# A change to a kernel

A Trainium2 kernel in raw Bass. Each change is traced through the code before it is run; then its result is given, and at the end why.

## The inputs

From the reference program:

~~~python
D_MODEL = 1024
BATCH = 1
SEQ = 1024
DEPTH = 1
PLE_DIM = 256
GRID_W = 64
H_DIFF = 4
DH_DIFF = 64
DV_DIFF = 2 * DH_DIFF
H_NA = 8
DH_NA = 64
WIN_R = 8
WIN_C = 16
N_BUCKETS = 32
MAX_DIST = 128
Q_BLOCK = 128
W_A = H_DIFF * DV_DIFF
W_B = H_NA * DH_NA
D_MIX = W_A + W_B
SPLITS = (
    2 * H_DIFF * DH_DIFF,
    2 * H_DIFF * DH_DIFF,
    W_A,
    W_A,
    W_B,
    W_B,
    W_B,
    W_B,
)
D_IN = sum(SPLITS)
EPS = 1e-6
NEG = -1e30
_first_inputs = first_inputs
_narrow_inputs = first_inputs
DEPTH_2 = 2
HEAD_DIM = 64
MIX_WIDTH = D_MODEL
N_HEADS_DIL = (MIX_WIDTH // 2) // HEAD_DIM
DIL_CONFIGS = ((128, 1), (512, 4), (2048, 16))
N_HEADS_MLA = (MIX_WIDTH // 2) // HEAD_DIM
MLA_NOPE = HEAD_DIM
MLA_ROPE = HEAD_DIM // 2
MLA_V = HEAD_DIM
Q_LORA = D_MODEL // 4
KV_LORA = D_MODEL // 8
D_FF = 4 * D_MODEL
ROPE_THETA = 10000.0
NEG_INF = -1e30
IN_SPLITS = (N_HEADS_DIL * HEAD_DIM, N_HEADS_DIL * HEAD_DIM, N_HEADS_DIL * HEAD_DIM, Q_LORA, KV_LORA, MLA_ROPE)
def setup_inputs(seed=0):
    out = dict(first_inputs(seed))
    for name, value in second_inputs(seed + 1).items():
        if name != "x":
            out[name + "_2"] = value
    return out
def setup_inputs(seed=0):
    import zlib
    import numpy as np
    out = dict(_drawn_inputs(seed))
    spreads = {}
    factors = {'b_mod_2': 8.0,
     'g_norm_mix_2': 8.0,
     'w_in_2': 2.918,
     'g_q_dil_2': 8.0,
     'g_k_dil_2': 8.0,
     'g_cq_2': 8.0,
     'w_q_up_2': 8.0,
     'g_ckv_2': 8.0,
     'w_kv_up_2': 4.89,
     'g_q_nope_2': 8.0,
     'g_q_rope_2': 8.0,
     'g_k_nope_2': 8.0,
     'g_k_rope_2': 8.0,
     'w_out_2': 2.904,
     'g_norm_mlp_2': 8.0}
    for name, (base, spread) in spreads.items():
        noise = np.random.default_rng([zlib.crc32(name.encode()), seed]).standard_normal(out[name].shape)
        drawn = base * np.exp(spread * noise) if base else spread * noise
        out[name] = jnp.asarray(drawn.astype(out[name].dtype))
    for name, factor in factors.items():
        out[name] = (out[name] * factor).astype(out[name].dtype)
    return out
~~~

## The kernel

This version passes the check below. Parts that the changes do not touch are left out, as marked.

~~~python
import math
from contextlib import ExitStack
import numpy as np
import concourse.bass as bass
from concourse import mybir
F32 = mybir.dt.float32
F32R = mybir.dt.float32r
I32 = mybir.dt.int32
ALU = mybir.AluOpType
ACT = mybir.ActivationFunctionType
AX_X = mybir.AxisListType.X
P = 128
S = 1024
D = 1024
T = S // P
KC = D // P
DEPTH_2 = 2
EPS = 1e-6
NEG = -1e30
CREDIT = 4
# ... lines 21 to 38 left out
NOPE, ROPE, DQ = 64, 32, 96
Q_LORA, KV_LORA = 256, 128
C4 = Q_LORA + KV_LORA + ROPE
D_FF = 4 * D
HID = 256
MLP_STEPS = D_FF // HID
DIL_CONFIGS = ((128, 1), (512, 4), (2048, 16))
PIECE = 1024
RAW_SLOTS, W_SLOTS = 3, 6
N_IN1, N_OUT, N_GATE = 32, 8, 10
ST_SLOTS = 3
EARLY = 4
FIRST_PIECES = N_IN1 + N_OUT + N_GATE
# ... lines 52 to 65 left out
    L, k = divmod(n - FIRST_PIECES, LAYER_PIECES)
# ... lines 67 to 69 left out
def scaled(n):
    return scaled_before(n + 1) > scaled_before(n)
# ... lines 72 to 74 left out
    L, k = divmod(n - FIRST_PIECES, LAYER_PIECES)
    return n - N_UP * L - min(max(k - N_LAT, 0), N_UP)
def t5_bucket(rel):
    half, exact = N_BUCKETS // 2, N_BUCKETS // 4
# ... lines 79 to 110 left out
def build_program(nc, A, out):
# ... lines 112 to 126 left out
    with ExitStack() as ctx:
# ... lines 128 to 131 left out
        ident = sb("ident", [P, P])
        mhalf = sb("mhalf", [P, 16])
# ... lines 134 to 143 left out
        ABC = sb("ABC", [P, DEPTH_2, 4, KC])
        BM = sb("BM", [P, DEPTH_2, 6 * KC])
# ... lines 146 to 148 left out
        SCOL = sb("SCOL", [P, DEPTH_2, 8])
        ss = sb("ss", [P, 2, 16])
        rs = sb("rs", [P, 2, 16])
# ... lines 152 to 155 left out
        ss1 = sb("ss1", [P, T])
        rs1 = sb("rs1", [P, T])
        c1 = ExitStack()
        X = sb("X", [P, T, D], c=c1)
        c1.close()
        c1 = ExitStack()
        Y = sb("Y", [P, T, D], c=c1)
# ... lines 163 to 175 left out
        XTh, XTl = sb("XTh", [P, KC, S], F32R, c2), sb("XTl", [P, KC, S], F32R, c2)
# ... lines 177 to 180 left out
        XN = sb("XN", [P, 4, D], c=c3)
        NF = sb("NF", [P, 2, 512], c=c3)
# ... lines 183 to 206 left out
        G2 = sb("G2", [P, 2, 512], c=c3)
# ... lines 208 to 210 left out
        MT = sb("MT", [P, 2, 512], c=c3)
# ... lines 212 to 245 left out
        ND = sb("ND", [P, T, DIL_KEYS], c=c2)
# ... lines 247 to 263 left out
        posf = sb("posf", [P, T], c=c2)
# ... lines 265 to 273 left out
        ps = ctx.enter_context(nc.psum_tensor("ps", [P, 8, 512], F32))
        passed = sem("passed")
        started, out_stored = sem("started"), sem("out_stored")
        done = {k: sem(f"stage_done_{k}") for k in ("sp", "act", "dve", "pool", "pe")}
# ... lines 278 to 280 left out
        def sems(stage, names):
# ... lines 282 to 289 stand in the diff
        diff_loop = sems("diff", "used full max exp tr pta ptb pv out comb sq rs")
        heads_all = sems("heads", "full max exp tr hi lo vhi vlo ot ot_copied back out")
        loads = "ld0 ld1 vld0 vld1 pos"
        AT = {"diff": {**diff_loop, **sems("diff", "ld0 ld1")}, "na": {**heads_all, **sems("na", loads + " bias")},
              "dil": {**heads_all, **sems("dil", loads + " bias qc nd0 nd1 nd2")}, "mla": {**heads_all, **sems("mla", loads)}}
# ... lines 295 to 300 stand in the diff
        loop_sems = [s for d in (diff_loop, mlp_loop) for s in d.values()]
        block = ctx.enter_context(nc.Block())
        STAGES_1 = 6
# ... lines 304 to 315 stand in the diff
                e.wait_ge(w_ready, n - RAW_SLOTS + 1)
# ... lines 317 to 330 left out
        def w_split_high(e, n, guarded=True):
# ... lines 332 to 337 left out
            e.activation(w_high(n), w_raw(n), ACT.Copy).then_inc(w_rounded, 1)
        def w_scale(e, n):
            e.wait_ge(w_loaded[n % RAW_SLOTS], 16 * (n // RAW_SLOTS) + 16)
# ... lines 341 to 347 stand in the diff
        def w_split_low(e, n):
            if scaled(n):
# ... lines 350 to 357 stand in the diff
                    w_load(who.e, n)
                if who.key == "act":
                    w_split_high(who.e, n)
                if who.key == "pool":
                    w_split_low(who.e, n)
        def ahead(first):
            return 5 if first == N_IN1 + N_OUT else EARLY
        class Plan:
            def __init__(self, first, count, spans):
                self.due, step = {}, -1
                begin = {n: a for p0, p1, a, z in spans for n in range(p0, p1)}
                released = {ring_place(n): z for p0, p1, a, z in spans for n in range(p0, p1) if up_piece(n) is None}
                for n in range(first + ahead(first), first + count):
                    step = max(min(step + 1, begin[n] - 1), step)
                    if up_piece(n) is not None:
                        step = max(step, 3)
                    if up_piece(n) is None:
                        step = max(step, released.get(ring_place(n) - W_SLOTS, 0))
                    self.due[n] = step
# ... lines 377 to 380 left out
        def dense(e, bank, xcols, cell, width, K=KC, hi=None, lo=None, first=False, last=False):
            hi, lo = hi if hi is not None else XTh, lo if lo is not None else XTl
            j = None
            for kc in range(K):
# ... lines 385 to 393 left out
                if last and kc < K - 1 and cell(kc + 1)[0] != n:
                    j.then_inc(w_used, 1)
            return j
# ... lines 397 to 498 stand in the diff
                self.s, self.L, self.kinds, self.tiles, self.plan = PJ[name], L, kinds, tiles, plan
                self.nt = len(tiles)
# ... lines 501 to 525 left out
        def proj_pe(who, pj):
            e, s, L = who.e, pj.s, pj.L
            def transposes(n):
                kd, m = pj.kinds[pj.tiles[n][0]], pj.tr[n]
# ... lines 530 to 535 stand in the diff
            for n in range(pj.nt + 2):
                if n < pj.nt:
# ... lines 538 to 543 left out
                    if n >= 4:
                        e.wait_ge(s["free"], L * pj.nt + n - 3)
                    last = t == T - 1 and not kd["needs_latents"]
                    dense(e, ps[:, n % 4, 0:kd["w"]], tok(t), kd["cell"], kd["w"], K=kd["K"], hi=kd["hi"], lo=kd["lo"],
# ... lines 548 to 557 stand in the diff
                    pj.mod.fold(e, (n - MOD_LAG - 9) // KC)
# ... lines 559 to 562 left out
        def proj_act(who, pj):
            e, s, L = who.e, pj.s, pj.L
            def high(n):
                t = pj.tiles[n][1]
                kd, m = pj.kinds[pj.tiles[n][0]], pj.tr[n]
                e.wait_ge(s["tr"], L * pj.ntr + m + 1)
                if m >= ST_SLOTS:
                    e.wait_ge(stored(s, m), L * 64 * uses(pj.ntr, m) + 64 * (m // ST_SLOTS))
                for q, (r, c0, c1) in enumerate(kd["parts"]):
                    i = e.activation(kd["hi_dst"](t, m, q), ps[0:r, 4 + m % pj.banks, c0:c1], ACT.Copy, scale=kd["scale"](q))
                i.then_inc(s["hi"], 1)
# ... lines 574 to 625 left out
            def low(n):
                t = pj.tiles[n][1]
                kd, m = pj.kinds[pj.tiles[n][0]], pj.tr[n]
                e.wait_ge(s["hi"], L * pj.ntr + m + 1)
                for q, (r, c0, c1) in enumerate(kd["parts"]):
                    j = e.scalar_tensor_tensor(kd["lo_dst"](t, m, q), ps[0:r, 4 + m % pj.banks, c0:c1], kd["scale"](q),
                                               kd["hi_dst"](t, m, q).bitcast(F32), ALU.mult, ALU.subtract)
                j.then_inc(s["lo"], 1)
# ... lines 634 to 674 left out
                e.tensor_tensor(rs[:, m % 2, 0:g1], ss[:, m % 2, 0:g1], mhalf[:, 0:g1], ALU.pow).then_inc(s["rs"], 1)
# ... lines 676 to 710 left out
        def qk_kind(dst, gain, first, by_head=False):
# ... lines 712 to 727 left out
            def __init__(self, name, L, i, heads_per, iters, run=None):
                self.s, self.L, self.i = AT[name], L, i
                self.own_heads = (L * iters + i) * heads_per
                L = L if run is None else run
                self.n = heads_per * T
                self.hp = heads_per
                self.units = (L * iters + i) * self.n
                self.heads = (L * iters + i) * heads_per
                self.own_units = self.own_heads * T
                self.heads0 = i * heads_per
# ... lines 738 to 773 left out
        def head_loaded(e, a, h, amount):
            e.wait_ge((a.s["ld0"], a.s["ld1"])[h % 2], (a.own_heads + h - h % 2) * (amount // 2) + amount)
            e.sem_inc(passed, 1)
# ... lines 777 to 784 stand in the diff
                for q in loop_sems:
                    e.sem_inc(q, CREDIT)
                e.sem_inc(started, 1)
            e.wait_ge(started, 1)
            load_x(who)
# ... lines 790 to 821 stand in the diff
                         qk_kind(KA_d, LC[:, L, 17:18], qkv0 + 4), mq_kind(L, 1, up0 + 1), v_kind("v", VA_d, qkv0 + 8),
# ... lines 823 to 828 left out
# ... lines 829 to 846 stand in the diff
        def proj(who, pj):
            if who.key == "sp":
                proj_sp(who, pj)
# ... lines 850 to 853 left out
            if who.key == "dve":
# ... lines 855 to 865 stand in the diff
                who.e.sem_inc(passed, 1)
# ... lines 867 to 1086 left out
                def squares(u):
                    e.wait_ge(s["pv"], a.c(u + 1))
                    e.wait_ge(s["rs"], a.c(u - 1))
                    e.activation(SQ3[:], ps[:, 6 + u % 2, 0:P], ACT.Square, scale=2.0 ** -40, accum_out=ss[:, 0, u % 2:u % 2 + 1]).then_inc(s["sq"], 1)
# ... lines 1091 to 1113 left out
                    e.tensor_tensor(rs[:, 0, c], rs[:, 1, c], ss[:, 1, c], ALU.mult).then_inc(s["rs"], 1)
# ... lines 1115 to 1118 left out
            def __init__(self, kind, run, nth):
                self.kind, self.s = kind, AT[kind]
                self.u0, self.g0, self.h0 = nth * N_UNITS, nth * N_GROUPS, nth * 8
                self.run, self.own = run, run * N_UNITS
                self.PTh, self.PTl, self.VS, self.VHL, self.OT = {
                    "na": (PTnh, PTnl, VSn, VHLn, OTn), "dil": (PTdh, PTdl, VSd, VHLd, OTd),
                    "mla": (PTmh, PTml, VSm, VHLm, OTm)}[kind]
                self.loads = {"na": 7, "dil": 5, "mla": 4}[kind]
                self.v_loads = {"na": 2, "dil": 3, "mla": 1}[kind]
                self.ycol = 0 if kind == "dil" else 512
# ... lines 1129 to 1133 left out
            def __init__(self, u):
                self.g = u % T // 4
                t = u % T
                self.first = na_tiles(t)[0] - 2 * self.g
                self.flat, self.width, self.nat, self.back = 0, NA_KEYS, 0, 768
                self.keys = [(slice(NA_START[t] * GRID_W, NA_START[t] * GRID_W + 512), 0),
                             (slice(NA_START[t] * GRID_W + 512, NA_START[t] * GRID_W + NA_KEYS), 512)]
                self.rest = [(slice(512, NA_KEYS), 0)]
                self.rest_rows = P
# ... lines 1143 to 1256 left out
            def high(u):
                G, r = divmod(u, 4)
                at = band(a, u)
                if r == 0:
                    ge(e, s["ot"], a.g0 + G - 1)
                c = slice(r * P, r * P + P)
                n = len(at.rest)
                e.wait_ge(s["tr"], 2 * (a.u0 + u) + 1)
                e.activation(a.PTh[:, G % 2, at.first:at.first + 4, c], ps[:, 4 + u % 2, :].rearrange("p (k q) -> p k q", q=P),
                             ACT.Copy).then_inc(s["hi"], 1)
                e.wait_ge(s["tr"], 2 * (a.u0 + u) + 2)
                rows = slice(0, at.rest_rows)
                e.activation(a.PTh[rows, G % 2, at.first + 4:at.first + 4 + n, c],
                             ps[rows, 7, 0:n * P].rearrange("p (k q) -> p k q", q=P), ACT.Copy).then_inc(s["hi"], 1)
# ... lines 1271 to 1517 left out
            def high(u):
                G, r = divmod(u, 4)
                if r == 0:
                    ge(e, s["ot"], a.g0 + G - 1)
                for b in range(2):
                    e.wait_ge(s["tr"], 2 * (a.u0 + u) + 1 + b)
                    e.activation(a.PTh[:, G % 2, 4 * b:4 * b + 4, r * P:r * P + P],
                                 ps[:, 4 + b, :].rearrange("p (k q) -> p k q", q=P), ACT.Copy).then_inc(s["hi"], 1)
# ... lines 1526 to 1552 left out
            def low(u):
                G, r = divmod(u, 4)
                for b in range(2):
                    e.wait_ge(s["hi"], 2 * (a.u0 + u) + 1 + b)
                    at = (slice(None), G % 2, slice(4 * b, 4 * b + 4), slice(r * P, r * P + P))
                    e.tensor_tensor(a.PTl[at], ps[:, 4 + b, :].rearrange("p (k q) -> p k q", q=P),
                                    a.PTh[at].bitcast(F32), ALU.subtract).then_inc(s["lo"], 1)
# ... lines 1560 to 1609 left out
        def distance_tables(who):
# ... lines 1611 to 1633 left out
            if who.key == "act":
                e.wait_ge(s["posf"], 1)
                for t in range(T):
# ... lines 1637 to 1640 left out
                    j.then_inc(s["abs"], 1)
        def dil_attention(who, L):
            e, key, s = who.e, who.key, AT["dil"]
# ... lines 1644 to 1650 stand in the diff
            if key == "sp":
                for slot in range(2):
                    e.dma_start(KMh[NOPE:DQ, slot, :].bitcast(F32), KR_d[0]).then_inc(s["pos"], 16)
# ... lines 1654 to 1657 left out
        def out_product(who, s, L, first, gated, turned):
            e, key = who.e, who.key
            n_t = 2 * T
            if key == "sp":
# ... lines 1662 to 1665 left out
                else:
                    e.dma_start(X[:], X_d.rearrange("t p d -> p t d")).then_inc(s["ld"], 16)
                    e.wait_ge(MD[L]["gst"], 32)
# ... lines 1669 to 1680 stand in the diff
                    j, t = divmod(n, T)
# ... lines 1682 to 1685 left out
                    dense(e, ps[:, n % 8, :], tok(t), in_cell(first + 4 * j, 2, 512), 512, first=(t == 0),
                          last=(t == T - 1)).then_inc(s["full"], 1)
                    if n in (0, 1):
# ... lines 1689 to 1694 stand in the diff
                for n in range(n_t):
# ... lines 1696 to 1698 left out
                    if gated is None:
                        e.tensor_tensor(X[:, t, c], ps[:, n % 8, :], X[:, t, c], ALU.add).then_inc(s["upd"], 1)
# ... lines 1701 to 1707 stand in the diff
                for k in range(2):
# ... lines 1709 to 1715 left out
            if key == "pool":
                for k in range(2):
                    e.wait_ge(s["th"], k + 1)
                    e.tensor_tensor(PLl[:, k, :], PR[:], PLh[:, k, :].bitcast(F32), ALU.subtract).then_inc(s["add"], 1)
# ... lines 1720 to 1732 stand in the diff
                    p0 = first + 5 * j
# ... lines 1734 to 1740 left out
                    dense(e, ps[:, 2 * (n % 4) + 1, :], tok(t), in_cell(p0 + 4, 2, 512), 512, K=2, hi=PLh, lo=PLl,
                          first=(t == 0)).then_inc(s["full"], 1)
                    if n in (0, 1):
# ... lines 1744 to 1757 stand in the diff
                    c = slice(j * 512, j * 512 + 512)
                    e.wait_ge(s["th"], 2 + n + 1)
                    e.drain()
                    e.tensor_scalar(G2[:, 1, :], G2[:, 0, :], 0.5, 0.5, ALU.mult, ALU.add)
# ... lines 1762 to 1768 stand in the diff
            def loaded(self, i):
                return self.s[f"ld{i % self.slots}"]
            def load(self, e, i):
                v, kc = divmod(i, KC)
# ... lines 1773 to 1776 left out
            def add(self, e, i):
                v, kc = divmod(i, KC)
                e.wait_ge(self.loaded(i), 16 * (i // self.slots) + 16)
                to, w, c = self.sums[:, v % 2, :], self.weights[:, i % self.slots, :], cact[:, kc:kc + 1]
# ... lines 1781 to 1858 left out
        def mkv_kind(L, half, piece):
# ... lines 1860 to 1865 left out
            return dict(kind="mkv", w=512, K=1, cell=lambda kc: (piece, 512 * half), hi=CKh, lo=CKl, needs_latents=True,
                        groups=[(0, 4, NOPE, 0)], step=128, nsum=4, eps=3, tr=[(P * b, 64) for b in range(4)],
# ... lines 1868 to 1876 left out
        def mlp_step(who, L, n0, step, turned):
            e, key, s = who.e, who.key, ML
# ... lines 1879 to 1885 stand in the diff
                        for n in (n0 + 4 + 2 * half, n0 + 5 + 2 * half):
# ... lines 1887 to 1902 left out
            if key == "pe":
                for half in range(2):
                    if mod and half == 1 and step >= 2 and step % 2 == 0 and step <= 12:
# ... lines 1906 to 1913 stand in the diff
                            e.wait_ge(w_ready, n0 + et + 1)
                        e.wait_ge(s["hf"], hs + k - 3)
                        bank = ps[:, k, :]
                        for kc in range(KC):
# ... lines 1918 to 1920 left out
                            xl = XTl[:, kc, half * 512:half * 512 + 512]
                            e.matmul(bank, w, xh, start=(kc == 0), stop=False)
# ... lines 1923 to 1928 stand in the diff
                    for q in range(8):
# ... lines 1930 to 1932 left out
                        bank = ps[:, 4 + (step * 16 + k) % (3 if mod else 4), :]
                        tq = slice((t % 4) * P, (t % 4) * P + P)
                        for et in range(2):
                            w = w_high(n0 + 2 + et)[:, col * 512:col * 512 + 512]
                            l = w_low(n0 + 2 + et)[:, col * 512:col * 512 + 512]
                            e.matmul(bank, Hh[:, half, et, tq], w, start=(et == 0), stop=False)
# ... lines 1939 to 1944 stand in the diff
# ... lines 1945 to 1952 left out
                for k in range(16):
                    t, col = divmod(k, 2)
                    cs = slice(col * 512, col * 512 + 512)
                    e.wait_ge(s["yfull"], ys + k + 1)
# ... lines 1957 to 1962 stand in the diff
# ... lines 1963 to 1968 left out
                    e.activation(Hh[:, half, et, :], QFm(k), ACT.Copy).then_inc(s["hh"], 1)
# ... lines 1970 to 1975 stand in the diff
                    e.wait_ge(s["hh"], hs + k + 1)
# ... lines 1977 to 1985 stand in the diff
            run(Eng(e, "sp"))
# ... lines 1987 to 2000 left out
        part = w[k0 * P:(k0 + k) * P, c0:c0 + c]
        part = part.reshape(k, P, -1).transpose(1, 0, 2).reshape(P, -1)
# ... lines 2003 to 2013 left out
    for L in range(DEPTH_2):
# ... lines 2015 to 2025 left out
def cols(a):
    return a.reshape(-1, P).T
# ... lines 2028 to 2062 left out
~~~

## The check

Each version is built for the chip and then run in the instruction-level simulator with its race detector on. The run must end, and the outputs must be finite and agree with the reference within bounds. A version can fail by a data race, a semaphore race, a deadlock, NaN or inf, wrong values, a read of memory that it has not written, or a refusal by the build. The simulator fills memory that was never written with NaN and refuses most reads of bytes that still belong to an earlier tile. The race detector takes semaphore waits and drains, with what follows from them, as order. Queue order serves between TensorE's matmuls and transposes, except in the row-tile case below; on another engine it does not order a compute instruction's write after an earlier compute instruction's read, whatever the distance. It also counts as data races, when nothing orders them, two engines on one PSUM bank and 32-partition quadrant, reads included; two matmuls from different row tiles of one tiling mode into one bank and quadrant; and two Pool instructions in which different Q7 cores both read or both write the same 16 partitions, the cores being counted from each operand's start partition. A wait on an engine's compute instruction covers its earlier compute instructions. Most reads of SBUF or PSUM bytes last written under another tensor's name are refused, padding included.

## Change 1, to the kernel above

~~~diff
--- before.py
+++ after.py
@@ -282,8 +282,7 @@
             return {n: sem(f"{stage}_{n}") for n in names.split()}
         PRE = sems("pre", "ld t5 t5v t5st tpst bst pos castp")
         TURN = sems("turn", "full hi lo")
-        NORM = sems("norm", "sq rs xn full f hi lo")
-        DT = sems("dist", "pos posf abs nd st0 st1")
+        NORM = sems("norm", "sq rs xn full f hi lo final")
         x_loaded, x_saved = sem("x_loaded"), sem("x_saved")
         proj_names = "full free sq sqf ss rs qn tr hi lo v vs0 vs1 vs2 vs3 st0 st1 st2"
         PJ = {n: sems(n, proj_names) for n in ("pj1", "pj2")}
@@ -295,6 +294,7 @@
         out_names = sems("out", "full upd")
         OU = {"out1": {**out_names, **sems("out1", "ld")}, "out2": {**out_names, **sems("out2", "ld")},
               "gate": sems("gate", "ld full upd th add")}
+        DT = {**sems("dist", "posf abs nd st0 st1"), "pos": AT["dil"]["pos"]}
         MD = [sems(f"mod{L}", ("ld0 ld1 ld2 ", "ld0 ld1 ")[L] + "taken acc full kept gst") for L in range(DEPTH_2)]
         mlp_loop = sems("mlp", "hfull hr hf hh hl yfull yt")
         ML = mlp_loop
@@ -304,12 +304,13 @@
         STAGES_L = 5
         class Eng:
             def __init__(self, e, key):
-                self.e, self.key = e, key
-            def barrier(self, k):
+                self.e, self.key, self.passed = e, key, 0
+            def barrier(self):
+                self.passed += 1
                 self.e.drain().then_inc(done[self.key], 1)
                 for o in done:
                     if o != self.key:
-                        self.e.wait_ge(done[o], k)
+                        self.e.wait_ge(done[o], self.passed)
                         self.e.sem_inc(passed, 1)
         def w_load(e, n):
             if n >= RAW_SLOTS:
@@ -341,7 +342,7 @@
             e.tensor_tensor(RAW[:, n % RAW_SLOTS, :], RAW[:, n % RAW_SLOTS, :], GT[:], ALU.mult).then_inc(w_scaled, 1)
         def gate_row(who, L):
             if who.key == "sp":
-                who.e.wait_ge(MD[L]["gst"], 32)
+                who.e.wait_ge(OU["out2"]["upd"], 2 * T * (2 + L))
                 who.e.dma_start(GT[:], GT_d[L, 1:2, :].to_broadcast([P, D])).then_inc(gate_loaded, 16)
             if who.key == "pool":
                 who.e.wait_ge(gate_loaded, 16 * L + 16)
@@ -350,8 +351,8 @@
                 e.drain()
             e.wait_ge(w_rounded, n + 1)
             e.tensor_tensor(w_low(n), w_raw(n), w_high(n).bitcast(F32), ALU.subtract).then_inc(w_ready, 1)
-        def early(who, first):
-            for n in range(first, first + ahead(first)):
+        def early(who, first, skip=0, until=None):
+            for n in range(first + skip, first + (ahead(first) if until is None else until)):
                 if who.key == "pool" and scaled(n):
                     w_scale(who.e, n)
                 if who.key == "sp":
@@ -397,102 +398,130 @@
         tok = lambda t: slice(t * P, t * P + P)
         def by_class(ap):
             return ap.rearrange("p (a r) -> p r a", r=4)
-        def nt(who, s, L, src, norm, first, cols=None, classes=0):
+        def nt(who, s, L, src, norm, first, cols=None, classes=0, led=None):
             e = who.e
             n_g = 2 * KC
-            if who.key == "sp":
-                early(who, first)
-            if who.key == "pool" and not norm:
+            turned = Turned(s, L, src, norm)
+            if norm:
+                nm = led if led is not None else Normed(L, src, cols, None)
+                if led is None:
+                    if who.key == "sp":
+                        early(who, first)
+                    if who.key == "act":
+                        nm.squares(e, 0)
+                        early(who, first)
+                        nm.high(e, 0, KC)
+                    if who.key == "pool":
+                        nm.roots(e, 0)
+                        early(who, first)
+                        nm.low(e, 0, KC)
+                    if who.key == "dve":
+                        nm.scale(e, 0)
+                        nm.shift(e, 0, KC)
+                    if who.key == "pe":
+                        turned.groups(e, 0, KC)
+                if who.key == "act":
+                    nm.squares(e, 1)
+                    nm.high(e, KC, n_g)
+                if who.key == "pool":
+                    nm.roots(e, 1)
+                    nm.low(e, KC, n_g)
+                if who.key == "dve":
+                    nm.scale(e, 1)
+                    nm.shift(e, KC, n_g)
+                if who.key == "pe":
+                    turned.ready(e, 0)
+                return turned
+            if who.key in ("sp", "pool"):
                 early(who, first)
             if who.key == "act":
-                if norm:
-                    for t in range(T):
-                        if t:
-                            e.drain()
-                        i = e.activation(XN[:, 0, :], src[:, t, :], ACT.Square, accum_out=ss1[:, t:t + 1])
-                    i.then_inc(s["sq"], 1)
-                    early(who, first)
                 for n in range(n_g):
                     g, kc = divmod(n, KC)
-                    if n == KC and not norm:
+                    if n == KC:
                         early(who, first)
-                    if norm:
-                        e.wait_ge(s["f"], L * n_g + n + 1)
-                        e.activation(XTh[:, kc, g * 512:g * 512 + 512], NF[:, n % 2, :], ACT.Copy).then_inc(s["hi"], 1)
-                    else:
-                        e.wait_ge(s["full"], L * n_g + n + 1)
-                        to, got = XTh[:, kc, g * 512:g * 512 + 512], ps[:, turn_bank(n), :]
-                        if kc < classes:
-                            to, got = by_class(to), got.rearrange("p (r a) -> p r a", r=4)
-                        e.activation(to, got, ACT.Copy).then_inc(s["hi"], 1)
-            if who.key == "pool" and norm:
-                e.wait_ge(s["sq"], L + 1)
-                e.sem_inc(passed, 1)
-                e.tensor_scalar(ss1[:], ss1[:], 1.0 / D, EPS, ALU.mult, ALU.add)
-                e.drain()
-                e.tensor_tensor(rs1[:], ss1[:], mhalf[:, 0:T], ALU.pow).then_inc(s["rs"], 1)
-                early(who, first)
+                    e.wait_ge(s["full"], L * n_g + n + 1)
+                    to, got = XTh[:, kc, g * 512:g * 512 + 512], ps[:, turned.bank(n), :]
+                    if kc < classes:
+                        to, got = by_class(to), got.rearrange("p (r a) -> p r a", r=4)
+                    e.activation(to, got, ACT.Copy).then_inc(s["hi"], 1)
+            if who.key == "dve":
                 for n in range(n_g):
                     g, kc = divmod(n, KC)
                     e.wait_ge(s["hi"], L * n_g + n + 1)
-                    e.sem_inc(passed, 1)
                     dst = slice(g * 512, g * 512 + 512)
-                    e.tensor_tensor(XTl[:, kc, dst], NF[:, n % 2, :], XTh[:, kc, dst].bitcast(F32),
-                                    ALU.subtract).then_inc(s["lo"], 1)
-            if who.key == "dve":
-                if norm:
-                    e.wait_ge(s["rs"], L + 1)
-                for g in range(2):
-                    if norm:
-                        if g:
-                            e.wait_ge(s["full"], L * n_g + KC)
-                        for t in range(4):
-                            e.tensor_scalar(XN[:, t, :], src[:, 4 * g + t, :], rs1[:, 4 * g + t:4 * g + t + 1], None,
-                                            ALU.mult).then_inc(s["xn"], 1)
-                    for kc in range(KC):
-                        n = g * KC + kc
-                        e.wait_ge(s["full"], L * n_g + n + 1)
-                        if norm:
-                            if n >= 2:
-                                e.wait_ge(s["lo"], L * n_g + n - 1)
-                            sc, sh = cols(kc)
-                            e.tensor_scalar(NF[:, n % 2, :], ps[:, turn_bank(n), :], sc, sh, ALU.mult,
-                                            ALU.add if sh is not None else ALU.bypass).then_inc(s["f"], 1)
-                        else:
-                            e.wait_ge(s["hi"], L * n_g + n + 1)
-                            dst = slice(g * 512, g * 512 + 512)
-                            to, got, high = XTl[:, kc, dst], ps[:, turn_bank(n), :], XTh[:, kc, dst].bitcast(F32)
-                            if kc < classes:
-                                to, got, high = by_class(to), got.rearrange("p (r a) -> p r a", r=4), by_class(high)
-                            e.tensor_tensor(to, got, high, ALU.subtract).then_inc(s["lo"], 1)
-            turned = Turned(s, L, src, norm)
+                    to, got, high = XTl[:, kc, dst], ps[:, turned.bank(n), :], XTh[:, kc, dst].bitcast(F32)
+                    if kc < classes:
+                        to, got, high = by_class(to), got.rearrange("p (r a) -> p r a", r=4), by_class(high)
+                    e.tensor_tensor(to, got, high, ALU.subtract).then_inc(s["lo"], 1)
             if who.key == "pe":
                 turned.groups(e, 0, KC)
                 turned.ready(e, 0)
             return turned
-        def turn_bank(n):
-            return n if n < 8 else 4 + n % 4
+        class Normed:
+            def __init__(self, L, src, cols, final):
+                self.s, self.L, self.src, self.cols, self.final = NORM, L, src, cols, final
+                self.n0, self.t0 = 2 * KC * L, T * L
+                self.turned = Turned(NORM, L, src, True)
+            def squares(self, e, g):
+                if g:
+                    e.wait_ge(self.s["full"], self.n0 + KC)
+                for t in range(4 * g, 4 * g + 4):
+                    if self.final is not None:
+                        e.wait_ge(*self.final(t))
+                    i = e.activation(XN[:, t % 4, :], self.src[:, t, :], ACT.Square, accum_out=ss1[:, t:t + 1])
+                i.then_inc(self.s["sq"], 1)
+            def roots(self, e, g):
+                c = slice(4 * g, 4 * g + 4)
+                e.wait_ge(self.s["sq"], 2 * self.L + g + 1)
+                e.tensor_scalar(ss1[:, c], ss1[:, c], 1.0 / D, EPS, ALU.mult, ALU.add)
+                e.drain()
+                e.tensor_tensor(rs1[:, c], ss1[:, c], mhalf[:, 0:4], ALU.pow).then_inc(self.s["rs"], 1)
+            def scale(self, e, g):
+                e.wait_ge(self.s["rs"], 2 * self.L + g + 1)
+                for t in range(4 * g, 4 * g + 4):
+                    e.tensor_scalar(XN[:, t % 4, :], self.src[:, t, :], rs1[:, t:t + 1], None, ALU.mult).then_inc(self.s["xn"], 1)
+            def shift(self, e, first, end):
+                for n in range(first, end):
+                    e.wait_ge(self.s["full"], self.n0 + n + 1)
+                    if n >= 2:
+                        e.wait_ge(self.s["lo"], self.n0 + n - 1)
+                    sc, sh = self.cols(n % KC)
+                    e.tensor_scalar(NF[:, n % 2, :], ps[:, self.turned.bank(n), :], sc, sh, ALU.mult,
+                                    ALU.add if sh is not None else ALU.bypass).then_inc(self.s["f"], 1)
+            def high(self, e, first, end):
+                for n in range(first, end):
+                    g, kc = divmod(n, KC)
+                    e.wait_ge(self.s["f"], self.n0 + n + 1)
+                    e.activation(XTh[:, kc, g * 512:g * 512 + 512], NF[:, n % 2, :], ACT.Copy).then_inc(self.s["hi"], 1)
+            def low(self, e, first, end):
+                for n in range(first, end):
+                    g, kc = divmod(n, KC)
+                    dst = slice(g * 512, g * 512 + 512)
+                    e.wait_ge(self.s["hi"], self.n0 + n + 1)
+                    e.tensor_tensor(XTl[:, kc, dst], NF[:, n % 2, :], XTh[:, kc, dst].bitcast(F32), ALU.subtract).then_inc(self.s["lo"], 1)
         class Turned:
             def __init__(self, s, L, src, norm):
                 self.s, self.src, self.norm = s, src, norm
                 self.n0, self.t0 = 2 * KC * L, T * L
+            def bank(self, n):
+                return n % 4 if n < 8 and self.norm else n if n < 8 else 4 + n % 4
             def groups(self, e, first, end):
                 for n in range(first, end):
                     g, kc = divmod(n, KC)
                     if self.norm and kc == 0:
                         e.wait_ge(self.s["xn"], self.t0 + 4 * g + 4)
-                    if n >= 8:
-                        e.wait_ge(self.s["f"] if self.norm else self.s["lo"], self.n0 + n - 3)
+                    if n >= 8 and not self.norm:
+                        e.wait_ge(self.s["lo"], self.n0 + n - 3)
+                    if n % 8 >= 4 and self.norm:
+                        e.wait_ge(self.s["f"], self.n0 + n - 3)
                     for t in range(4):
                         c = slice(kc * P, kc * P + P)
                         x = XN[:, t, c] if self.norm else self.src[:, 4 * g + t, c]
-                        i = e.transpose(ps[:, turn_bank(n), t * P:t * P + P], x, ident[:])
+                        i = e.transpose(ps[:, self.bank(n), t * P:t * P + P], x, ident[:])
                     i.then_inc(self.s["full"], 1)
             def ready(self, e, g):
                 e.wait_ge(self.s["hi"], self.n0 + KC * (g + 1))
                 e.wait_ge(self.s["lo"], self.n0 + KC * (g + 1))
-            def evicted(self, e):
-                e.wait_ge(self.s["f"], self.n0 + 2 * KC)
         class Proj:
             def __init__(self, name, L, kinds, tiles, plan, rounds, turned):
                 self.turned = turned
@@ -530,6 +559,8 @@
                 e.wait_ge(s["qn"], L * pj.ntr + m + 1)
                 if m >= pj.banks:
                     e.wait_ge(s["lo"], L * pj.ntr + m - pj.banks + 1)
+                if m < 4:
+                    e.wait_ge(pj.turned.s["f"], pj.turned.n0 + 2 * KC - 3 + m)
                 for b, (src0, w) in enumerate(kd["tr"]):
                     i = e.transpose(ps[0:w, 4 + m % pj.banks, b * P:b * P + P], QN[:, m % 3, src0:src0 + w], ident[:])
                 i.then_inc(s["tr"], 1)
@@ -548,10 +579,8 @@
                           first=(t == 0), last=last).then_inc(s["full"], 1)
                     if last:
                         e.drain().then_inc(w_used, 1)
-                if n in (0, 1):
-                    pj.turned.groups(e, KC + 4 * n, KC + 4 * n + 4)
-                if n == 2:
-                    pj.turned.evicted(e)
+                if n in (1, 2):
+                    pj.turned.groups(e, KC + 4 * n - 4, KC + 4 * n)
                 if n - 2 in pj.tr:
                     transposes(n - 2)
                 if pj.mod and n >= MOD_LAG + 9 and (n - MOD_LAG - 9) % KC == 0 and (n - MOD_LAG - 9) // KC < 6:
@@ -777,8 +806,8 @@
         def head_free(e, a, h):
             e.wait_ge(a.s["used"], a.heads + h - 1 + CREDIT)
             e.sem_inc(passed, 1)
-        def barrier(who, k):
-            who.barrier(k)
+        def barrier(who):
+            who.barrier()
         def run(who):
             e, key = who.e, who.key
             if key == "dve":
@@ -790,32 +819,33 @@
             prepare(who)
             if key in ("act", "dve"):
                 e.wait_ge(x_loaded, 16)
-            barrier(who, 1)
+            barrier(who)
             turned = nt(who, NORM, 0, X, True, 0, lambda kc: (BC[:, kc:kc + 1], None))
             kinds = [qk_kind(QA_d, SCOL[:, 0, 0:1], 0), qk_kind(KA_d, BC[:, 9:10], 4), v_kind("v", VA_d, 8), v_kind("z", ZA_d, 12),
                      qk_kind(QB_d, SCOL[:, 0, 1:2], 16), qk_kind(KB_d, BC[:, 11:12], 20), v_kind("v", VB_d, 24), v_kind("z", ZB_d, 28)]
             spans = [(4 * j, 4 * j + 4, 8 * j, 8 * j + 7) for j in range(8)]
             proj(who, Proj("pj1", 0, kinds, [(j, t) for j in range(8) for t in range(T)], Plan(0, N_IN1, spans),
                            [1] * (8 * T), turned))
-            barrier(who, 2)
+            barrier(who)
             diff_attention(who)
-            barrier(who, 3)
+            barrier(who)
             na_attention(who)
-            barrier(who, 4)
+            barrier(who)
             turned = nt(who, TURN, 0, Y, False, N_IN1)
             out_product(who, OU["out1"], 0, N_IN1, None, turned)
             distance_tables(who)
-            barrier(who, 5)
+            barrier(who)
             ple_load(who)
             turned = nt(who, TURN, 1, X, False, N_IN1 + N_OUT)
             gate(who, turned)
-            barrier(who, 6)
             for L in range(DEPTH_2):
-                b = STAGES_1 + L * STAGES_L
                 first = FIRST_PIECES + L * LAYER_PIECES
                 out0 = first + N_IN2
                 mlp0 = out0 + N_OUT
-                turned = nt(who, NORM, 1 + 2 * L, X, True, first, lambda kc: (ABC[:, L, 0, kc:kc + 1], ABC[:, L, 1, kc:kc + 1]))
+                if L == 0:
+                    if key in ("sp", "act", "pool"):
+                        early(who, first, 1)
+                turned = nt(who, NORM, 1 + 2 * L, X, True, first, led=norm_of(1 + 2 * L))
                 save_x(who, L)
                 up0, qkv0 = first + N_LAT, first + N_LAT + N_UP
                 kinds = [lat_kind(L, first), qk_kind(QA_d, SCOL[:, L, 2:3], qkv0, True), mq_kind(L, 0, up0),
@@ -829,18 +859,22 @@
                 spans = [(n, n + count, order.index((j, 0)), order.index((j, T - 1))) for j, n, count in pieces]
                 proj(who, Proj("pj2", L, kinds, order, Plan(first, N_IN2, spans),
                                [1] * T + [2] * (2 * T) + [3] * T, turned))
-                barrier(who, b + 1)
+                barrier(who)
                 dil_attention(who, L)
-                barrier(who, b + 2)
+                barrier(who)
                 mla_attention(who, L)
-                barrier(who, b + 3)
+                barrier(who)
                 turned = nt(who, TURN, 2 + L, Y, False, out0, classes=4)
                 out_product(who, OU["out2"], L, out0, L, turned)
-                barrier(who, b + 4)
-                gate_row(who, L)
-                turned = nt(who, NORM, 2 + 2 * L, X, True, mlp0, lambda kc: (ABC[:, L, 2, kc:kc + 1], ABC[:, L, 3, kc:kc + 1]))
+                if key == "sp":
+                    gate_row(who, L)
+                    early(who, mlp0, 2)
+                turned = nt(who, NORM, 2 + 2 * L, X, True, mlp0, led=norm_of(2 + 2 * L))
+                if key == "pool":
+                    gate_row(who, L)
+                if key in ("act", "pool"):
+                    early(who, mlp0, 2)
                 mlp(who, L, mlp0, turned)
-                barrier(who, b + 5)
             if key == "sp":
                 e.dma_start(out.rearrange("(t p) d -> p t d", p=P), X[:]).then_inc(out_stored, 16)
                 e.wait_ge(out_stored, 16)
@@ -855,11 +889,20 @@
                 proj_dve(who, pj)
             if who.key == "pe":
                 proj_pe(who, pj)
+        def norm_of(stage):
+            L, part = divmod(stage - 1, 2)
+            cols = lambda kc: (ABC[:, L, 2 * part, kc:kc + 1], ABC[:, L, 2 * part + 1, kc:kc + 1])
+            done = (0, 1, None, 2)[stage - 1 if stage < 4 else 3]
+            if stage == 3:
+                last = CREDIT + 16 * MLP_STEPS - 16
+                return Normed(stage, X, cols, lambda t: (ML["yt"], last + 2 * t + 2))
+            return Normed(stage, X, cols, lambda t: (NORM["final"], done * T + t + 1))
         def load_x(who):
             if who.key == "sp":
                 who.e.dma_start(X[:], A["x"].rearrange("(t p) d -> p t d", p=P)).then_inc(x_loaded, 16)
         def save_x(who, L):
             if who.key == "sp":
+                who.e.wait_ge(*norm_of(1 + 2 * L).final(T - 1))
                 who.e.dma_start(X_d.rearrange("t p d -> p t d"), X[:]).then_inc(x_saved, 16)
             if who.key in ("sp", "dve"):
                 who.e.wait_ge(x_saved, L * 16 + 16)
@@ -1644,7 +1687,7 @@
             if key == "sp":
                 e.dma_start(LM[:], A["logstep"]).then_inc(s["pos"], 16)
             if key == "pool":
-                e.wait_ge(s["pos"], L * 16 + 16)
+                e.wait_ge(s["pos"], L * 16 + 64)
             band_heads(who, Heads("dil", L, 1 + 2 * L))
         def mla_attention(who, L):
             e, key, s = who.e, who.key, AT["mla"]
@@ -1669,12 +1712,23 @@
                     e.dma_start(GT[:], GT_d[L, 0:1, :].to_broadcast([P, D])).then_inc(s["ld"], 16)
                 for n in range(first + EARLY, first + N_OUT):
                     w_load(e, n)
+            nm = norm_of(2 + 2 * L) if gated is not None else None
             if key == "act":
                 for n in range(first + EARLY, first + N_OUT):
                     w_split_high(e, n)
+                if nm is not None:
+                    early(who, first + N_OUT, 0, 2)
+                    nm.squares(e, 0)
+                    nm.high(e, 0, KC)
             if key == "pool":
                 for n in range(first + EARLY, first + N_OUT):
                     w_split_low(e, n)
+                if nm is not None:
+                    early(who, first + N_OUT, 0, 2)
+                    nm.roots(e, 0)
+                    nm.low(e, 0, KC)
+            if key == "sp" and nm is not None:
+                early(who, first + N_OUT, 0, 2)
             if key == "pe":
                 L = L if gated is None else 1 + L
                 for n in range(n_t):
@@ -1689,6 +1743,10 @@
                         turned.groups(e, KC + 4 * n, KC + 4 * n + 4)
                     if t == T - 1:
                         e.drain().then_inc(w_used, 1)
+                    if nm is not None and n == 13:
+                        e.wait_ge(s["upd"], L * n_t + 12)
+                    if nm is not None and n in (13, 14):
+                        nm.turned.groups(e, 4 * n - 52, 4 * n - 48)
             if key == "dve":
                 e.wait_ge(s["ld"], 16 if gated is None else L * 32 + 32)
                 L = L if gated is None else 1 + L
@@ -1701,7 +1759,13 @@
                     else:
                         e.tensor_tensor(MT[:, n % 2, :], ps[:, n % 8, :], GT[:, c], ALU.mult).then_inc(s["upd"], 1)
                         e.drain()
-                        e.tensor_tensor(X[:, t, c], MT[:, n % 2, :], X[:, t, c], ALU.add)
+                        i = e.tensor_tensor(X[:, t, c], MT[:, n % 2, :], X[:, t, c], ALU.add)
+                        if j == 1:
+                            i.then_inc(NORM["final"], 1)
+                        if n == 12:
+                            nm.scale(e, 0)
+                        if n in (13, 14):
+                            nm.shift(e, 4 * n - 52, 4 * n - 48)
         def ple_load(who):
             e, key, s = who.e, who.key, OU["gate"]
             if key == "sp":
@@ -1720,13 +1784,18 @@
         def gate(who, turned):
             e, key, s = who.e, who.key, OU["gate"]
             first = N_IN1 + N_OUT
+            nm = norm_of(1)
             plan = Plan(first, N_GATE, [(first + 5 * j, first + 5 * j + 5, T * j, T * j + T - 1) for j in range(2)])
             if key == "sp":
                 for n in range(first + ahead(first), first + N_GATE):
                     w_load(e, n)
+                early(who, FIRST_PIECES, 0, 1)
             if key == "pool":
                 for n in range(first + ahead(first), first + N_GATE):
                     w_split_low(e, n)
+                early(who, FIRST_PIECES, 0, 1)
+                nm.roots(e, 0)
+                nm.low(e, 0, KC)
             if key == "pe":
                 for n in range(2 * T):
                     j, t = divmod(n, T)
@@ -1744,14 +1813,25 @@
                         turned.groups(e, KC + 4 * n, KC + 4 * n + 4)
                     if t == T - 1:
                         e.drain().then_inc(w_used, 1)
+                    if n == 14:
+                        e.wait_ge(s["upd"], 14)
+                    if n >= 14:
+                        nm.turned.groups(e, 4 * n - 56, 4 * n - 52)
             if key == "act":
                 for n in range(2 * T):
+                    if n == 12:
+                        early(who, FIRST_PIECES, 0, 1)
+                    if n == 14:
+                        nm.squares(e, 0)
+                    if n == 15:
+                        nm.high(e, 0, 4)
                     for piece in plan.splits(n):
                         w_split_high(e, piece)
                     e.wait_ge(s["full"], n + 1)
                     if n >= 1:
                         e.wait_ge(s["upd"], n)
                     e.activation(G2[:, 0, :], ps[:, 2 * (n % 4), :], ACT.Tanh, scale=0.5).then_inc(s["th"], 1)
+                nm.high(e, 4, KC)
             if key == "dve":
                 for n in range(2 * T):
                     j, t = divmod(n, T)
@@ -1762,7 +1842,14 @@
                     e.drain()
                     e.tensor_tensor(G2[:, 1, :], ps[:, 2 * (n % 4) + 1, :], G2[:, 1, :], ALU.mult).then_inc(s["upd"], 1)
                     e.drain()
-                    e.tensor_tensor(X[:, t, c], G2[:, 1, :], X[:, t, c], ALU.add)
+                    i = e.tensor_tensor(X[:, t, c], G2[:, 1, :], X[:, t, c], ALU.add)
+                    if j == 1:
+                        i.then_inc(NORM["final"], 1)
+                    if n == 13:
+                        nm.scale(e, 0)
+                    if n == 14:
+                        nm.shift(e, 0, 4)
+                nm.shift(e, 4, KC)
         class Mod:
             def __init__(self, L, weights, sums, slots, bank):
                 self.L, self.s, self.weights, self.sums, self.slots, self.bank = L, MD[L], weights, sums, slots, bank
@@ -1879,7 +1966,9 @@
             hs = L * (4 * MLP_STEPS) + step * 4 + CREDIT
             ys = L * (16 * MLP_STEPS) + step * 16 + CREDIT
             mod = Mod(1, WM2, MA2, MOD_SLOTS_2, 7) if L == 0 else None
-            more = step < MLP_STEPS - 1
+            last = step == MLP_STEPS - 1
+            more = not last or L == 0
+            nm = norm_of(3) if last and L == 0 else None
             if key == "sp":
                 for half in range(2):
                     if more:
@@ -1906,8 +1995,6 @@
                         mod.fold(e, step // 2 - 1)
                     for et in range(2):
                         k = half * 2 + et
-                        if step == 0 and half == 0:
-                            turned.groups(e, KC + 4 * et, KC + 4 * et + 4)
                         if step == 0 and k == 2:
                             turned.ready(e, 1)
                         if half == 0:
@@ -1923,6 +2010,8 @@
                             e.matmul(bank, w, xl, start=False, stop=False)
                             j = e.matmul(bank, l, xh, start=False, stop=(kc == KC - 1))
                         j.then_inc(s["hfull"], 1)
+                        if step == 0 and half == 0:
+                            turned.groups(e, KC + 4 * et, KC + 4 * et + 4)
                 e.wait_ge(w_ready, n0 + 4)
                 for half in range(2):
                     e.wait_ge(s["hl"], hs + 2 * half + 2)
@@ -1939,6 +2028,8 @@
                             e.matmul(bank, Hl[:, half, et, tq], w, start=False, stop=False)
                             j = e.matmul(bank, Hh[:, half, et, tq], l, start=False, stop=(et == 1))
                         j.then_inc(s["yfull"], 1)
+                        if nm is not None and k in (13, 15):
+                            nm.turned.groups(e, 2 * k - 26, 2 * k - 22)
             if key == "dve":
                 def hidden(k):
                     half, et = divmod(k, 2)
@@ -1957,6 +2048,12 @@
                     e.tensor_tensor(X[:, t, cs], ps[:, 4 + (step * 16 + k) % (3 if mod else 4), :], X[:, t, cs], ALU.add).then_inc(s["yt"], 1)
                     if mod and k % 4 == 3 and 4 * step < N_MOD:
                         mod.add(e, 4 * step + k // 4)
+                    if nm is not None and k == 11:
+                        nm.scale(e, 0)
+                    if nm is not None and k == 14:
+                        nm.shift(e, 0, 4)
+                if nm is not None:
+                    nm.shift(e, 4, KC)
             if key == "act":
                 for k in range(4):
                     half, et = divmod(k, 2)
@@ -1970,6 +2067,9 @@
                 if more:
                     for n in (n0 + 6, n0 + 7):
                         w_split_high(e, n, guarded=False)
+                if nm is not None:
+                    nm.squares(e, 0)
+                    nm.high(e, 0, KC)
             if key == "pool":
                 for k in range(4):
                     half, et = divmod(k, 2)
@@ -1977,9 +2077,13 @@
                     e.tensor_tensor(Hl[:, half, et, :], QFm(k), Hh[:, half, et, :].bitcast(F32), ALU.subtract).then_inc(s["hl"], 1)
                 if more:
                     for n in (n0 + 6, n0 + 7):
-                        w_scale(e, n)
+                        if scaled(n):
+                            w_scale(e, n)
                     for n in (n0 + 6, n0 + 7):
                         w_split_low(e, n)
+                if nm is not None:
+                    nm.roots(e, 0)
+                    nm.low(e, 0, KC)
         QFm = lambda k: MT[:, k % 2, :]
         @block.sync
         def _(e):
~~~

### Trace

1. Hunks in order.
 - NORM gains `final`. DT drops its own `pos` and borrows `AT["dil"]["pos"]`, so it moves below AT.
 - `barrier` counts itself.
 - `gate_row` waits on out2's `upd` instead of `gst`. `early` gains `skip` and `until`.
 - `nt` is split. `Normed` works in halves of four tiles on XN, NF, ss1, rs1. `bank` maps norm turns 0..7 to banks 0..3 and 8..15 to 4..7.
 - `proj_pe` issues second-half turns at n = 1, 2. Its transposes wait on `f`.
 - `run` loses the barriers after gate, after out2 and after mlp. `norm_of` and the `save_x` wait are new.
 - dil waits `L * 16 + 64`.
 - out_product, gate and the last MLP step of layer 0 run the next norm's first half.

2. Counts. Stages 0..4 each give two `sq` and two `rs`; the waits `2 * L + g + 1` agree. `final` rises only for j == 1: 8 in gate, 8 in each out2. The offsets `(0, 1, None, 2)` give 0, 8 and 16 for stages 1, 2 and 4. Stage 3 uses `yt`: last = 4 + 256 - 16 = 244, and step 15 of layer 0 starts at ys = 240 + 4 = 244. Tile 3 asks for 252, which is k = 7. These match.

3. Gate banks. Tile n uses 2*(n%4) and the next. After dense 14 the PE waits `upd` 14, so tiles 12 (banks 0, 1) and 13 (banks 2, 3) are consumed, then turns 0..3 write banks 0..3. Turns 4..7 wait `f` at n-3. Is there a cycle? DVE scales after n = 13 and needs `rs`; Pool's roots need `sq`; ACT squares at n = 14 needs `final` 4, incremented at n = 11. DVE's shift after 14 needs ACT's `high(e, 0, 4)`, placed before tanh 15. No cycle.

4. XTh overwrite in gate. `high` writes columns 0:512; the last gate read there is n = 11. ACT has already waited `full` 15, which covers earlier TensorE work. Pool's XTl writes follow `hi`. Ordered.

5. out2. Tile n uses bank n%8. After dense 13, `upd` at base + 12 frees banks 0..3 (tiles 8..11). DVE scales at 12 and shifts at 13 and 14; the PE turns 0..3 after dense 13 and 4..7 after dense 14. Each wait has an earlier producer. GT's reload waits `upd` 32 or 48, the last multiply that reads GT, and SP met `gst` earlier. Pieces mlp0 and mlp0+1 feed the hidden product, so the prefetch before `gate_row` does not appear to need GT.

6. Does losing the barrier after out2 expose MT, which the MLP reuses? DVE's second `scale` waits `rs`, from squares that wait `final` for tile 7, set by the last add that reads MT. Same-engine order is therefore carried through semaphores. RAW reads of X by `scale` are covered by the same chain.

7. Second-half turns use banks 4..7. In proj they wait `xn` at t0 + 8, which follows every DVE gate or MLP operation. Turns 12..15 wait `f`. Proj transposes with m < 4 wait `f` at n0 + 13 + m, covering turn 12 + m in bank 4 + m. In the MLP, `ready(e, 1)` at k = 2 precedes the y banks.

8. Layer 0's last MLP step. Turns 0..3 after k = 13 use hidden banks 0..3, which are drained because the PE waited `hl`. DVE scales after k = 11, shifts after 14 and 15. PE k = 14 posts `yfull` after the first turns, whose inputs exist by k = 11. No cycle. `more` is now also true there, so layer 1's first four pieces are fetched by the step itself, and `if L == 0` guards the other fetch.

9. Removed barrier after mlp, for L = 0: what replaces it? `save_x` makes SP wait `norm_of(3).final(7)`, that is `yt` 260, before X is copied to X_d. That closes the first trip.

10. For L = 1, what replaces it? No `nt` or `save_x` follows. After `mlp(who, L, mlp0, turned)` the loop ends and the code goes straight to `if key == "sp":` with `e.dma_start(out.rearrange("(t p) d -> p t d", p=P), X[:])`. The only wait printed there is `out_stored` after the DMA, which guards the store's own completion.

11. What has SP observed by then? In step 15 of layer 1, `last` is true and `more = not last or L == 0` is false, so its printed loop loads nothing. Its last loads are in step 14, pieces up to n0+7; with three RAW slots `w_load` waits `w_ready` for piece n0+4 of that step. That increment follows a weight split, not the step-15 y sums. `mod` is None for L = 1. Meanwhile DVE still runs, for k = 0..15, `e.tensor_tensor(X[:, t, cs], ps[...], X[:, t, cs], ALU.add).then_inc(s["yt"], 1)`, writing every tile of X. Those writes end at `yt` = 4 + 256 + 256 = 516, and no printed SP wait asks for 516 or anything near it.

12. Could an unseen line close it? The body of `mlp` and part of SP's step are left out. They are unchanged, and previously the barrier gave this order; no printed line gives it now. The Trainium skill says that engines are independent and synchronise only through semaphores, so the SP-issued read of X and the DVE writes are unordered.

13. Remaining places. dil's 64 = 48 + 16 rests on distance-table loads left out. Whether G2 shares bytes with XN is decided in lines left out. Neither is counted as a fault.

14. Weighing. The staged norms hold together in banks, counts and order. The store of X to `out` has lost the barrier that was its only visible order after layer 1's final adds, on every schedule. The detector should meet SP's DMA read against DVE's writes of X. Stale output values would be the same fault seen later, so a data race is forecast first.

Verdict before the run: it fails with a data race (chance of passing: 7 in 100).

### Result

The version failed with a data race.

~~~text
RaceCondition: Single-core race (core 0)
READ(X) without proper synchronization with prior op WRITE(X) which is DVE instruction #3756, but this READ is only synchronized with DVE instructions through #3755. The current op is SDMA packets on HWDGE queue of SP (qSPDynamicHW) engines 0,1,2,3,4,5,6,7,8,9,10,11,12,13,14,15 (#1153 on engine 0).
Prior Instruction I-16564 : DVE TensorTensor wait:S[mlp_yfull]>=481 out=[dt.float32@X_set+6144:[[8192, 128], [1, 512]]] in=[dt.float32@ps_set+2048:[[4096, 128], [1, 512]], dt.float32@X_set+6144:[[8192, 128], [1, 512]]] op=AluOpType.add  update:S[mlp_yt]++1
Current Instruction I-1913 :  SP DMACopy out=[dt.float32@out_set:[[1024, 128], [131072, 8], [1, 1024]]] in=[dt.float32@X_set:[[8192, 128], [1024, 8], [1, 1024]]] queue=qSPDynamicHW mode=Copy oob_is_err=True cce_op=AluOpType.bypass single_packet=False ant_dge_precooked=True  update:S[out_stored]+=16
~~~

## Trying a fix

Steps 10 to 12 found it. I-1913 is the store to `out`; `mlp_yfull` 481 with X_set+6144 is layer 1, MLP step 13, k = 12, tile 6. SP is ordered only through DVE #3755. It must wait for `yt` 516 before the store.

~~~diff
--- before.py
+++ after.py
@@ -877,4 +877,5 @@
                 mlp(who, L, mlp0, turned)
             if key == "sp":
+                e.wait_ge(ML["yt"], CREDIT + 16 * MLP_STEPS * DEPTH_2)
                 e.dma_start(out.rearrange("(t p) d -> p t d", p=P), X[:]).then_inc(out_stored, 16)
                 e.wait_ge(out_stored, 16)
~~~

`yt` gets 4 credits and 16 increments in each of 16 steps of two layers: 4 + 512 = 516, reached by DVE's last add to X. That wait covers DVE's earlier writes, and no DVE add depends on SP's store, so no cycle arises. The store is the last work of the program, so little can hide behind it. What remains is wrong values from the staged norms, or an end-of-run matter that the removed barrier covered. Chance of passing: 93 in 100.

The patched version passed the check.

The pass confirms that the wait for `yt` 516 orders the store to `out` after DVE's adds, with no second fault behind it in the simulator; the patched version was not run on a chip. It cures the fault. One DMA reads all of X, so it needs the last add and no order is superfluous. The removed barriers stay removed, and no part of the change is given up.

## Why change 1 failed

The deciding rule is the Trainium skill's: engines run independently and synchronise only through semaphores. Before the change, `barrier(who, b + 5)` stood between `mlp` and the store: DVE drained and SP waited on `done`. SP's partial order, which ends just before the add at k = 12 of step 13, probably comes through the weight ring and PE's reuse of y banks, some of whose waits are left out. A chip could store X before its last sums, so harm is real (not run).

The trace in hindsight. The forecast was right. Steps 10 and 11 decided it. Step 11 speaks only of step 15's writes, whereas the message names an earlier one; the unordered stretch is longer than the trace shows, with the same cause. Its end count, 516, is the value that the patched version waits for. Step 12's doubt about unseen lines is settled by the message. Step 5's remark on GT and both items of step 13 rested on left-out lines; the patched version keeps that code and passes the check.

To carry over. When a stage barrier is removed from a loop body, check what follows the last trip as well as the next trip: a final DMA store must be ordered after the last write of every tile it reads, by a wait, a chain of waits, a barrier or, where the engine that issues the store made the write itself, an explicit drain. Where one engine makes all those writes, one wait on its last write is enough.
